# A change to a kernel

A Trainium2 kernel in Tile. Each change is traced through the code before it is run; then its result is given, and at the end why.

## The inputs

From the reference program:

~~~python
D_MODEL = 1024
BATCH = 1
SEQ = 1024
DEPTH = 2
CTX_LEN = 256
GRID_W = 64
MIX_WIDTH = D_MODEL
ATTN_HEADS = 4
ATTN_QK_DIM = 64
ATTN_V_DIM = 2 * ATTN_QK_DIM
Q_W = ATTN_HEADS * 2 * ATTN_QK_DIM
ATTN_WIDTH = ATTN_HEADS * ATTN_V_DIM
CONV_WIDTH = MIX_WIDTH - ATTN_WIDTH
CONV_GROUPS = 8
CONV_K = 3
K_OFF = Q_W
V_OFF = 2 * Q_W
B_OFF = V_OFF + ATTN_WIDTH
C_OFF = B_OFF + CONV_WIDTH
X_OFF = C_OFF + CONV_WIDTH
EVEN_IN = X_OFF + CONV_WIDTH
CHUNK = 128
CMLP_GROUPS = 4
CMLP_WIDTH = MIX_WIDTH
N_EXPERTS = 16
EXPERT_HIDDEN = D_MODEL
CAPACITY_FACTOR = 2
ROPE_THETA = 10000.0
NORM_EPS = 1e-6
Q_BLOCK = 128
N_EVEN = (DEPTH + 1) // 2
N_ODD = DEPTH // 2
kernel_name = "hybrid_diffattn_shortconv_chunkmlp_ecmoe_dit"
_first_inputs = setup_inputs
~~~

The reference program's inputs, by name, type and shape:

~~~text
x: float32 [1, 1024, 1024]
c: float32 [1, 1024]
ctx: float32 [1, 256, 1024]
c_ctx: float32 [1024]
w_mod: float32 [2, 1024, 6144]
b_mod: float32 [2, 6144]
norm1: float32 [2, 1024]
norm2: float32 [2, 1024]
even_w_in: float32 [1, 1024, 3072]
even_lambda: float32 [1, 4, 64]
even_subln: float32 [1, 128]
even_conv_w: float32 [1, 3, 512]
odd_w_in: float32 [1, 1024, 2048]
odd_v_norm: float32 [1, 1024]
odd_w_s: float32 [1, 4, 128, 128]
odd_b_s: float32 [1, 4, 128]
w_out: float32 [2, 1024, 1024]
w_router: float32 [2, 1024, 16]
w_gate: float32 [2, 16, 1024, 1024]
w_up: float32 [2, 16, 1024, 1024]
w_down: float32 [2, 16, 1024, 1024]
final_norm: float32 [1024]
~~~

## The kernel

This version passes the check below. Parts that the changes do not touch are left out, as marked.

~~~python
from contextlib import ExitStack
import concourse.bass as bass
import concourse.tile as tile
from concourse import mybir
F32 = mybir.dt.float32
F32R = mybir.dt.float32r
BF = mybir.dt.bfloat16
I32 = mybir.dt.int32
AF = mybir.ActivationFunctionType
OP = mybir.AluOpType
AX = mybir.AxisListType
PSUM = bass.MemoryType.PSUM
DRAM = bass.MemoryType.DRAM
P = 128
D = 1024
KC = 8
SEQ = 1024
NT = 8
CTX = 256
NCT = 2
HEADS = 4
NE = 16
CAP = 128
EPS = 1e-6
ARENA = 52 * 1024 - 64
SHAPES = {
    "sizes": (D, SEQ, CTX),
}
class Buf:
    def __init__(self, arena, off, words, ap):
        self.arena, self.off, self.words, self.ap = arena, off, words, ap
    def free(self):
        self.arena.release(self.off, self.words)
    def alias(self, shape, dt):
        return self.arena.view(self.off, shape, dt)
    def __getitem__(self, k):
        return self.ap[k]
class Arena:
    def __init__(self, nc, ctx, words):
        self.nc = nc
        self.base = (nc.sbuf_base + 63) // 64 * 64
        ctx.enter_context(nc.sbuf_tensor("arena", [P, words], F32))
        self.count = 0
        self.segs = [[0, words, 0]]
        self.clock = 0
        self.zone = {}
    def _find(self, words, lo, hi, at=False, pack=False):
        grid = min(words & -words, 1024)
        best = None
        segs = [[max(s, lo), min(s + n, hi), t] for s, n, t in self.segs if s < hi and s + n > lo]
        for i, (first, last, _) in enumerate(segs):
            for start in range(lo if at else (first + grid - 1) // grid * grid, last, grid):
# ... lines 53 to 62 left out
    def words(shape, dt):
        n = 1
        for s in shape:
            n *= s
        return n, ((n if dt != BF else (n + 1) // 2) + 15) // 16 * 16
    def room(self, shape, zone):
        return self._find(self.words(shape, F32)[1], *self.zone[zone]) is not None
    def alloc(self, shape, dt=F32, zone="work", at=None, pack=False):
        n, words = self.words(shape, dt)
        if zone == "work" and words <= 64:
            zone = "tiny"
        if at is not None:
            best = self._find(words, at, at + words, True)
        else:
            best = self._find(words, *self.zone[zone], pack=pack or zone in ("raw", "rows"))
        if best is None:
            raise RuntimeError(f"no room for {words} in {zone} {at} {self.zone.get(zone)}: {self.segs}")
        off = best[1]
        self._take(off, words)
        ap = self.view(off, shape, dt)
        return Buf(self, off, words, ap)
    def view(self, off, shape, dt):
        n, _ = self.words(shape, dt)
        self.count += 1
        t = self.nc.alloc_sbuf_tensor_at(f"buf{self.count}", [P, n], dt, offset=self.base + 4 * off)
        ap = t.ap()
        names = "abcd"[:len(shape)]
        if len(shape) > 1:
            ap = ap.rearrange(f"p ({' '.join(names)}) -> p {' '.join(names)}", **dict(zip(names, shape)))
        return ap
    def _take(self, off, words):
        out = []
        for s, n, t in self.segs:
            e = s + n
            if e <= off or s >= off + words:
                out.append([s, n, t])
                continue
            if s < off:
                out.append([s, off - s, t])
            if e > off + words:
                out.append([off + words, e - off - words, t])
        self.segs = out
    def release(self, off, words):
        self.clock += 1
        self.segs.append([off, words, self.clock])
        self.segs.sort()
class Net:
    def __init__(self, tc, ctx, a, out, manual=False):
# ... lines 111 to 113 left out
        ps = ctx.enter_context(tc.tile_pool(name="ps", bufs=1, space=PSUM))
        dr = ctx.enter_context(tc.tile_pool(name="dr", bufs=1, space=DRAM))
        self.A = Arena(self.nc, ctx, ARENA)
        self.PS = ps.tile([P, 8, 512], F32, name="psum")
        self.X = dr.tile([SEQ, D], F32, name="xbuf")
        self.H2 = dr.tile([SEQ, D], F32, name="h2buf")
        self.QD = dr.tile([NT, P, HEADS, 3, P], F32, name="qbuf")
        self.MD = dr.tile([NT, P, KC, 2, P], F32, name="mixbuf")
        self.MR = dr.tile([2, 4, D], F32, name="modrows")
        self.dbg = {}
    def bank(self, b, n=1):
        return self.PS[:, b:b + n, :].rearrange("p a b -> p (a b)")
    def split(self, hi, lo, src):
        self.nc.scalar.copy(hi, src)
        self.nc.vector.tensor_tensor(out=lo, in0=src, in1=hi.bitcast(F32), op=OP.subtract)
    def bcast_load(self, dst, src_row, n):
        self.nc.sync.dma_start(dst, bass.AP(tensor=src_row.tensor, offset=src_row.offset,
                                            ap=[[0, P], [1, n]]))
    def rsqrt(self, dst, ss, scale, n):
        nc, A = self.nc, self.A
# ... lines 134 to 144 left out
        for _ in range(3):
            if n == 1:
                nc.vector.scalar_tensor_tensor(t, dst, v, dst, op0=OP.mult, op1=OP.mult)
            else:
                nc.vector.tensor_tensor(out=t, in0=dst, in1=dst, op=OP.mult)
                nc.vector.tensor_tensor(out=t, in0=t, in1=v, op=OP.mult)
            nc.vector.scalar_tensor_tensor(dst, t, 1.5, dst, op0=OP.subtract, op1=OP.mult, reverse0=True)
        w.free()
    def constants(self):
        nc, A, a = self.nc, self.A, self.a
# ... lines 155 to 158 left out
        self.before = A.alloc([P], BF, zone="const")
        nc.vector.tensor_scalar(self.before.ap, ij.ap.bitcast(I32), 0.0, None, op0=OP.is_gt)
# ... lines 161 to 173 left out
        def put(r, n, ap):
            nc.sync.dma_start(rows[r:r + n, :], ap)
        put(0, 8, a["c"].rearrange("o (k p) -> (o k) p", p=P))
        put(8, 8, a["c_ctx"].rearrange("(k p) -> k p", p=P))
# ... lines 178 to 184 left out
        self.cols = A.alloc([P], zone="const")
        nc.scalar.copy(self.cols.ap, pt)
        rows.free()
        self.sc = A.alloc([2, KC], zone="const")
# ... lines 189 to 200 left out
        self.neglam = A.alloc([1], zone="const")
        nc.vector.tensor_tensor(out=self.neglam.ap, in0=e2[:, 1:2], in1=e2[:, 0:1], op=OP.subtract)
        nc.vector.tensor_scalar(self.neglam.ap, self.neglam.ap, -0.2, None, op0=OP.add)
        for b in (lam, pr, s2, e2):
            b.free()
    def first_mods(self):
        nc, A, a = self.nc, self.A, self.a
        acc = A.alloc([2 * D])
        rows = self.PS[0:1, 4:8, :]
        for k in range(KC):
            w = A.alloc([2 * D], zone="big")
            nc.sync.dma_start(w.ap, a["w_mod"][0, k * P:(k + 1) * P, 0:2 * D])
            if k == 0:
                nc.vector.tensor_scalar(acc.ap, w.ap, self.sc[:, 0, k:k + 1], None, op0=OP.mult)
# ... lines 215 to 222 left out
        row = A.alloc([2 * D])
        nc.scalar.copy(row[0:1, :], rows)
        pc = self.bank(3)[:, :16]
        for j in range(16):
# ... lines 227 to 229 left out
    def feature_cols(self, l, s, acc, bank=2):
        pc = self.bank(bank)[:, :16]
        for j in range(16):
            self.nc.tensor.matmul(pc[:, j:j + 1], acc[:, j * P:(j + 1) * P], self.onec.ap, start=True, stop=True)
        acc.free()
        self.finish_cols(l, s, pc)
    def finish_cols(self, l, s, pc):
        nc, A = self.nc, self.A
        m = A.alloc([16])
        nc.vector.tensor_tensor(out=m.ap, in0=pc, in1=self.cols[:, 48 + 16 * l:64 + 16 * l], op=OP.add)
        sh, sc = A.alloc([KC], zone="const"), A.alloc([KC], zone="const")
        nc.vector.tensor_copy(sh.ap, m[:, 0:8])
        nc.vector.scalar_tensor_tensor(sc.ap, m[:, 8:16], 1.0, self.cols[:, 16 + 8 * l:24 + 8 * l],
                                       op0=OP.add, op1=OP.mult)
        self.shift[l, s], self.scale[l, s] = sh, sc
        m.free()
    def late_mods(self, passes):
        nc, A, a = self.nc, self.A, self.a
        steps = [(l, c0, k, c) for l, c0 in passes for k in range(KC) for c in (0, D)]
        tiles, accs = {}, {}
        def fetch(i):
            if i >= len(steps):
                return
            l, c0, k, c = steps[i]
            w = A.alloc([D])
            nc.sync.dma_start(w.ap, a["w_mod"][l, k * P:(k + 1) * P, c0 + c:c0 + c + D])
            tiles[i] = w
        for i in range(2):
            fetch(i)
        for i, (l, c0, k, c) in enumerate(steps):
            if k == 0 and c == 0:
                acc = A.alloc([2 * D])
                if c0:
                    nc.vector.memset(acc.ap, 0.0)
                    nc.sync.dma_start(acc[0:1, :], a["b_mod"][l:l + 1, c0:c0 + 2 * D])
            fetch(i + 2)
            w = tiles.pop(i)
            if c0 == 0 and k == 0:
                nc.vector.tensor_scalar(acc[:, c:c + D], w.ap, self.sc[:, 0, k:k + 1], None, op0=OP.mult)
            else:
                nc.vector.scalar_tensor_tensor(acc[:, c:c + D], w.ap, self.sc[:, 0, k:k + 1], acc[:, c:c + D],
                                               op0=OP.mult, op1=OP.add)
            w.free()
            yield
            if k < KC - 1 or c == 0:
                continue
            if c0:
                for j in range(4):
                    pr = self.bank(7)[0:1, :]
                    nc.tensor.matmul(pr, self.onec.ap, acc[:, j * 512:(j + 1) * 512], start=True, stop=True)
                    row = A.alloc([512])
                    cols = slice((j % 2) * 512, (j % 2 + 1) * 512)
                    if c0 == 4 * D and j < 2:
                        g = A.alloc([512])
                        nc.sync.dma_start(g[0:1, :], a["norm2"][l:l + 1, cols])
                        nc.vector.scalar_tensor_tensor(row[0:1, :], pr, 1.0, g[0:1, :], op0=OP.add, op1=OP.mult)
                        g.free()
                    else:
                        nc.scalar.copy(row[0:1, :], pr)
                    nc.gpsimd.dma_start(self.MR[l:l + 1, (c0 - 2 * D) // D + j // 2, cols], row[0:1, :])
                    row.free()
                    yield
                acc.free()
            else:
                self.feature_cols(l, 0, acc, 7)
                yield
    def xn_tile(self, src, dst, banks):
        nc, A = self.nc, self.A
        x = A.alloc([D])
        nc.sync.dma_start(x.ap, src)
        sq = A.alloc([D])
        st = A.alloc([2])
        nc.scalar.activation(sq.ap, x.ap, AF.Square, accum_out=st[:, 0:1])
        self.rsqrt(st[:, 1:2], st[:, 0:1], 1.0 / D, 1)
        nc.vector.tensor_scalar(sq.ap, x.ap, st[:, 1:2], None, op0=OP.mult)
        pt = self.bank(banks, 2).rearrange("p (k n) -> p k n", k=KC)
        for k in range(KC):
            nc.tensor.transpose(pt[:, k, :], sq[:, k * P:(k + 1) * P], self.ident.ap)
        nc.scalar.copy(dst, pt)
        for b in (x, sq, st):
            b.free()
    def modulate(self, hi, lo, xn, scale, shift, n):
        nc, A = self.nc, self.A
        for k in range(KC):
            t = A.alloc([n])
            nc.scalar.activation(hi[:, k], xn[:, k], AF.Identity, bias=shift[:, k:k + 1], scale=scale[:, k:k + 1])
            nc.vector.tensor_scalar(t.ap, xn[:, k], scale[:, k:k + 1], shift[:, k:k + 1], op0=OP.mult, op1=OP.add)
            nc.vector.tensor_tensor(out=lo[:, k], in0=t.ap, in1=hi[:, k].bitcast(F32), op=OP.subtract)
            t.free()
    def conv_weights(self, cc):
        nc, A, a = self.nc, self.A, self.a
        w = {}
        for name, off in (("c", 2048), ("x", 2560), ("b", 1536)):
            raw = A.alloc([KC, P], zone="big")
            nc.sync.dma_start(raw.ap, a["even_w_in"][0].rearrange("(k p) n -> p k n", p=P)
                              [:, :, off + cc * P:off + (cc + 1) * P])
            hi, lo = A.alloc([KC, P], F32R, zone="big"), A.alloc([KC, P], F32R, zone="big")
            self.split(hi.ap, lo.ap, raw.ap)
            raw.free()
            w[name] = (hi, lo)
        return w
    def fmm(self, out, w, hT, n0, n):
        nc = self.nc
        (wh, wl), (hh, hl) = w, hT
        for k in range(KC):
            r = slice(n0, n0 + n)
            nc.tensor.matmul(out, wl[:, k, :], hh[:, k, r], start=(k == 0), stop=False)
            nc.tensor.matmul(out, wh[:, k, :], hl[:, k, r], start=False, stop=False)
            nc.tensor.matmul(out, wh[:, k, :], hh[:, k, r], start=False, stop=(k == KC - 1))
    def conv(self, cc, w, step):
        nc, A = self.nc, self.A
        bk = {"c": 0, "x": 2, "b": 4}
        for name in ("c", "x", "b"):
            for blk in range(2):
                self.fmm(self.bank(bk[name] + blk), w[name], self.hT, blk * 512, 512)
                step()
        gc = A.alloc([SEQ])
        nc.scalar.copy(gc.ap, self.bank(0, 2))
        u = A.alloc([SEQ])
        nc.vector.tensor_tensor(out=u.ap, in0=self.bank(2, 2), in1=gc.ap, op=OP.mult)
        y = gc
        cw = [self.cols[:, 32 + 4 * i + cc:33 + 4 * i + cc] for i in range(3)]
        nc.vector.tensor_scalar(y.ap, u.ap, cw[1], None, op0=OP.mult)
        nc.vector.scalar_tensor_tensor(y[:, 1:], u[:, :-1], cw[0], y[:, 1:], op0=OP.mult, op1=OP.add)
        nc.vector.scalar_tensor_tensor(y[:, :-1], u[:, 1:], cw[2], y[:, :-1], op0=OP.mult, op1=OP.add)
        nc.vector.tensor_tensor(out=y.ap, in0=self.bank(4, 2), in1=y.ap, op=OP.mult)
        m = A.alloc([2, SEQ], F32R)
        self.split(m[:, 0], m[:, 1], y.ap)
        for i in range(2):
            nc.gpsimd.dma_start(self.MD[:, :, HEADS + cc, i, :].rearrange("t p n -> p t n"),
                                m[:, i].bitcast(F32).rearrange("p (t n) -> p t n", t=NT))
        for b in (gc, u, m):
            b.free()
        for hi, lo in w.values():
            hi.free()
            lo.free()
    def head_weights(self, off, zone="big"):
        nc, A, a = self.nc, self.A, self.a
        raw = A.alloc([KC, P], zone=zone)
        nc.sync.dma_start(raw.ap, a["even_w_in"][0].rearrange("(k p) n -> p k n", p=P)[:, :, off:off + P])
        hi, lo = A.alloc([KC, P], F32R, zone=zone), A.alloc([KC, P], F32R, zone=zone)
        self.split(hi.ap, lo.ap, raw.ap)
        raw.free()
        return hi, lo
    def rope(self, dst, src, blk, scale):
        nc, A = self.nc, self.A
        r = slice(blk * 512, (blk + 1) * 512)
        kf = A.alloc([512])
        rot = A.alloc([512])
        nc.scalar.activation(kf.ap, src, AF.Copy, scale=scale)
        nc.vector.stream_shuffle(rot.ap, kf.ap, [(i + 16) % 32 for i in range(32)])
        nc.vector.tensor_tensor(out=rot.ap, in0=rot.ap, in1=self.sin[:, r], op=OP.mult)
        nc.vector.tensor_tensor(out=kf.ap, in0=kf.ap, in1=self.cos[:, r], op=OP.mult)
        nc.vector.tensor_tensor(out=dst, in0=kf.ap, in1=rot.ap, op=OP.add)
        kf.free()
        rot.free()
    def q_pass(self, h, w, step):
        nc, A = self.nc, self.A
        for blk in range(2):
            b = self.bank(2 * (h % 2) + blk)
            self.fmm(b, w, self.hT, blk * 512, 512)
            q = A.alloc([512])
            self.rope(q.ap, b, blk, 0.125)
            o = A.alloc([4, 3, P], F32R)
            q4 = q.ap.rearrange("p (t n) -> p t n", t=4)
            for m in range(2):
                s, d = slice(64 * m, 64 * m + 64), slice(64 - 64 * m, 128 - 64 * m)
                nc.scalar.copy(o[s, :, m, :], q4[s])
                nc.scalar.copy(o[d, :, m, :], q4[s])
                nc.vector.tensor_tensor(out=o[s, :, 2, :], in0=q4[s], in1=o[s, :, m, :].bitcast(F32), op=OP.subtract)
            nc.gpsimd.dma_start(self.QD[blk * 4:blk * 4 + 4, :, h].rearrange("t p i n -> p t i n"), o.ap.bitcast(F32))
            q.free()
            o.free()
            step()
        for x in w:
            x.free()
    def v_pass(self, w):
        nc = self.nc
        wh, wl = w
        for t in range(NT + NCT):
            hh, hl = self.hT if t < NT else self.cT
            r = slice((t % NT) * P, (t % NT + 1) * P)
            b = self.bank(4 + t % 2)
            for k in range(KC):
                nc.tensor.matmul(b, hl[:, k, r], wh[:, k, :], start=(k == 0), stop=False)
                nc.tensor.matmul(b, hh[:, k, r], wl[:, k, :], start=False, stop=False)
                nc.tensor.matmul(b, hh[:, k, r], wh[:, k, :], start=False, stop=(k == KC - 1))
            nc.scalar.copy(self.V[:, t, :], b)
    def k_pass(self, h, w):
        nc, A = self.nc, self.A
        kr = A.alloc([SEQ + CTX])
        for blk in range(2):
            b = self.bank(2 * (h % 2) + blk)
            self.fmm(b, w, self.hT, blk * 512, 512)
            self.rope(kr[:, blk * 512:(blk + 1) * 512], b, blk, 1.0)
        b = self.bank(4 + h % 2)[:, :CTX]
        self.fmm(b, w, self.cT, 0, CTX)
        nc.scalar.copy(kr[:, SEQ:], b)
        for m in range(2):
            s, d = slice(64 * m, 64 * m + 64), slice(64 - 64 * m, 128 - 64 * m)
            kt = self.kT[:, h, m, :]
            nc.scalar.copy(kt[s], kr[s, :])
            nc.vector.tensor_tensor(out=kt[d], in0=kr[s, :], in1=kt[s].bitcast(F32), op=OP.subtract)
        kr.free()
        for x in w:
            x.free()
    def layer0_mix(self):
        nc, A, a = self.nc, self.A, self.a
        A.zone["big"], A.zone["work"] = (20480, 38400), (38400, 49152)
        hh, hl = A.alloc([KC, SEQ], F32R, at=0), A.alloc([KC, SEQ], F32R, at=8192)
        ch, cl = A.alloc([KC, CTX], F32R, at=16384), A.alloc([KC, CTX], F32R, at=18432)
        self.cos, self.sin = A.alloc([SEQ], at=49152), A.alloc([SEQ], at=50176)
        self.hT, self.cT = (hh, hl), (ch, cl)
        xn_t, xn_c = hl.alias([KC, SEQ], F32), cl.alias([KC, CTX], F32)
        def xn(t):
            self.xn_tile(a["x"][0, t * P:(t + 1) * P, :], xn_t[:, :, t * P:(t + 1) * P], 0)
        self.first_mods()
        for t in range(4):
            xn(t)
        w = self.conv_weights(0)
        for t in range(4, 8):
            xn(t)
        for b in range(2):
            r = slice(b * 512, (b + 1) * 512)
            self.modulate(hh[:, :, r], hl[:, :, r], xn_t[:, :, r], self.scale[0, 0], self.shift[0, 0], 512)
        nc.sync.dma_start(self.cos.ap, a["rope_cos"])
        nc.sync.dma_start(self.sin.ap, a["rope_sin"])
        mods = self.late_mods(((0, 2 * D), (0, 4 * D), (1, 0)))
        def step(n):
            for _ in range(n):
                next(mods, None)
        for cc in range(4):
            wn = self.conv_weights(cc + 1) if cc < 3 else None
            self.conv(cc, w, lambda: step(2))
            w = wn
        self.V = A.alloc([NT + NCT, 512], at=20480)
        A.zone["big"] = (30720, 38400)
        qw = [self.head_weights(0)]
        for h in range(HEADS):
            if h < 3:
                qw.append(self.head_weights((h + 1) * P))
            self.q_pass(h, qw[h], lambda: step(1))
        for _ in mods:
            pass
        for t in range(NCT):
            self.xn_tile(a["ctx"][0, t * P:(t + 1) * P, :], xn_c[:, :, t * P:(t + 1) * P], 6)
        self.modulate(ch.ap, cl.ap, xn_c, self.scale[0, 1], self.shift[0, 1], CTX)
        A.zone["big"], A.zone["work"], A.zone["raw"] = (30720, 38912), (46080, 49152), (38912, 40960)
        vw = self.convert_block(*self.load_block(a["even_w_in"][0], 1024, 4))
        A.zone["big"] = (40960, 46080)
        kw = [self.head_weights(512)]
        self.v_pass(vw)
        for x in vw:
            x.free()
        self.kT = A.alloc([HEADS, 2, SEQ + CTX], F32R, at=30720)
        for h in range(HEADS):
            if h < 3:
                kw.append(self.head_weights(512 + (h + 1) * P))
            self.k_pass(h, kw[h])
        for b in (hh, hl, ch, cl, self.cos, self.sin):
            b.free()
    def load_block(self, src, c0, nraw, zone="raw"):
        kk = KC // nraw
        raws = []
        def load(i):
            raw = self.A.alloc([kk, 512], zone=zone)
            self.nc.sync.dma_start(raw.ap, src.rearrange("(k p) n -> p k n", p=P)[:, i * kk:(i + 1) * kk, c0:c0 + 512])
            raws.append(raw)
        return load, raws, nraw
    def convert_block(self, load, raws, nraw):
        A = self.A
        hi, lo = (A.alloc([KC, 512], F32R, zone="big", pack=True) for _ in range(2))
        kk = KC // nraw
        for i in range(nraw):
            while len(raws) <= i:
                load(len(raws))
            self.split(hi[:, i * kk:(i + 1) * kk], lo[:, i * kk:(i + 1) * kk], raws[i].ap)
            raws[i].free()
        return hi, lo
    def attention(self):
        nc, A, a = self.nc, self.A, self.a
        NK = SEQ + CTX
        A.zone["work"], A.zone["raw"] = (0, 20480), (40960, 49152)
        blocks = [self.load_block(a["w_out"][0], 512 * n, 2) for n in range(2)]
        for load, _, n in blocks:
            for i in range(n):
                load(i)
        KB = ((0, 512), (512, 512), (1024, 256))
        units = [(t, h) for t in range(NT) for h in range(HEADS)]
        qts, st, osb = {}, {}, {}
        def load_q(t):
            q = A.alloc([HEADS, 3, P], F32R)
            nc.sync.dma_start(q.ap.bitcast(F32), self.QD[t])
            qts[t] = q
        def scores(u):
            t, h = units[u]
            if h == 0:
                if t + 1 < NT:
                    load_q(t + 1)
                st[t] = A.alloc([4, 4])
                osb[t] = A.alloc([HEADS, P])
            q = qts[t]
            p = A.alloc([2, NK])
            sm = A.alloc([4, 2])
            for m in range(2):
                S = self.bank(3 * m, 3)
                s = slice(64 * m, 64 * m + 64)
                for c0, n in KB:
                    nc.tensor.matmul(S[:, c0:c0 + n], q[:, h, m, :], self.kT[:, h, m, c0:c0 + n],
                                     start=True, stop=False)
                    nc.tensor.matmul(S[:, c0:c0 + n], q[s, h, 2, :], self.kT[s, h, m, c0:c0 + n],
                                     start=False, stop=True)
            for m in range(2):
                S = self.bank(3 * m, 3)[:, :NK]
                nc.vector.tensor_reduce(out=sm[:, 0, m:m + 1], in_=S, axis=AX.X, op=OP.max, negate=True)
                nc.scalar.activation(p[:, m], S, AF.Exp, bias=sm[:, 0, m:m + 1], accum_out=sm[:, 1, m:m + 1])
            return p, sm
        def values(u, p, sm):
            t, h = units[u]
            nc.vector.reciprocal(sm[:, 2, :], sm[:, 1, :])
            nc.vector.tensor_copy(st[t][:, 0, h:h + 1], sm[:, 2, 0:1])
            nc.vector.tensor_scalar(sm[:, 3, 0:1], sm[:, 1, 0:1], sm[:, 2, 1:2], self.neglam.ap,
                                    op0=OP.mult, op1=OP.mult)
            nc.vector.scalar_tensor_tensor(p[:, 0], p[:, 1], sm[:, 3, 0:1], p[:, 0], op0=OP.mult, op1=OP.add)
            sm.free()
            aT = A.alloc([10, P])
            for g, n in ((0, 4), (4, 4), (8, 2)):
                b = self.bank(6 + (g // 4) % 2).rearrange("p (j n) -> p j n", n=P)[:, :n, :]
                for j in range(n):
                    nc.tensor.transpose(b[:, j, :], p[:, 0, (g + j) * P:(g + j + 1) * P], self.ident.ap)
                nc.scalar.copy(aT[:, g:g + n], b)
            p.free()
            o = self.bank(7)[:, :P]
            for j in range(10):
                r = slice(h * P, (h + 1) * P)
                nc.tensor.matmul(o, aT[:, j], self.V[:, j, r], start=(j == 0), stop=(j == 9))
            aT.free()
            nc.scalar.copy(osb[t][:, h, :], o)
            sq = A.alloc([P])
            nc.scalar.activation(sq.ap, o, AF.Square, accum_out=st[t][:, 1, h:h + 1])
            sq.free()
            if h == 0 and t:
                finish(t - 1)
        def finish(t):
            s, o = st[t], osb[t]
            nc.vector.tensor_tensor(out=s[:, 1], in0=s[:, 1], in1=s[:, 0], op=OP.mult)
            nc.vector.tensor_tensor(out=s[:, 1], in0=s[:, 1], in1=s[:, 0], op=OP.mult)
            self.rsqrt(s[:, 2], s[:, 1], 1.0 / P, 4)
            nc.vector.tensor_tensor(out=s[:, 2], in0=s[:, 2], in1=s[:, 0], op=OP.mult)
            for h in range(HEADS):
                nc.vector.tensor_scalar(o[:, h], o[:, h], s[:, 2, h:h + 1], None, op0=OP.mult)
            b = self.bank(6).rearrange("p (j n) -> p j n", n=P)
            for h in range(HEADS):
                nc.tensor.transpose(b[:, h, :], o[:, h, :], self.ident.ap)
            y = A.alloc([HEADS, P])
            nc.vector.tensor_scalar(y.ap, b, self.subln.ap, None, op0=OP.mult)
            m = A.alloc([HEADS, 2, P], F32R)
            self.split(m[:, :, 0, :], m[:, :, 1, :], y.ap)
            nc.gpsimd.dma_start(self.MD[t, :, 0:HEADS], m.ap.bitcast(F32))
            for x in (y, m, s, o, qts[t]):
                x.free()
        load_q(0)
        prev = None
        for u in range(len(units)):
            p = scores(u)
            if prev is not None:
                values(u - 1, *prev)
            prev = p
        values(len(units) - 1, *prev)
        finish(NT - 1)
        self.V.free()
        self.kT.free()
        A.zone["big"], A.zone["work"], A.zone["ring"] = (20480, 36864), (0, 11264), (11264, 20480)
        A.zone["rows"] = (36864, 40960)
        return [self.convert_block(*b) for b in blocks]
    def project(self, l, mix, resid, w, dbg=None):
        nc, A, a = self.nc, self.A, self.a
        g1, sh2, a2 = (A.alloc([D], zone="rows") for _ in range(3))
        for i, b in ((0, g1), (1, sh2), (2, a2)):
            self.bcast_load(b.ap, self.MR[l, i], D)
        wr = A.alloc([KC, NE], zone="rows")
        nc.sync.dma_start(wr.ap, a["w_router"][l].rearrange("(k p) n -> p k n", p=P))
        self.probs = A.alloc([NT, NE], zone="const")
        pl = self.bank(6)[:, :NT * NE].rearrange("p (t n) -> p t n", t=NT)
        def router(t, h2):
            pt = self.bank(4, 2).rearrange("p (k n) -> p k n", k=KC)
            for k in range(KC):
                nc.tensor.transpose(pt[:, k, :], h2[:, k * P:(k + 1) * P], self.ident.ap)
            hT = A.alloc([KC, P])
            nc.scalar.copy(hT.ap, pt)
            for k in range(KC):
                nc.tensor.matmul(pl[:, t, :], hT[:, k, :], wr[:, k, :], start=(k == 0), stop=(k == KC - 1))
            nc.scalar.copy(self.probs[:, t, :], pl[:, t, :])
            hT.free()
            h2.free()
        prev = None
        for t in range(NT):
            self.pump()
            mh, ml, done = mix(t)
            x = A.alloc([D])
            nc.sync.dma_start(x.ap, resid(t))
            b = 2 * (t % 2)
            for k in range(KC):
                for n in range(2):
                    wh, wl = w[n]
                    o = self.bank(b + n)
                    nc.tensor.matmul(o, ml[:, k], wh[:, k], start=(k == 0), stop=False)
                    nc.tensor.matmul(o, mh[:, k], wh[:, k], start=False, stop=False)
                    nc.tensor.matmul(o, mh[:, k], wl[:, k], start=False, stop=(k == KC - 1))
            done()
            if prev is not None:
                router(*prev)
            y = A.alloc([D])
            nc.vector.tensor_tensor(out=y.ap, in0=self.bank(b, 2), in1=g1.ap, op=OP.mult)
            nc.vector.tensor_tensor(out=x.ap, in0=x.ap, in1=y.ap, op=OP.add)
            nc.gpsimd.dma_start(self.X[t * P:(t + 1) * P, :], x.ap)
            st = A.alloc([2])
            nc.scalar.activation(y.ap, x.ap, AF.Square, accum_out=st[:, 0:1])
            self.rsqrt(st[:, 1:2], st[:, 0:1], 1.0 / D, 1)
            h2 = A.alloc([D])
            nc.vector.scalar_tensor_tensor(h2.ap, x.ap, st[:, 1:2], a2.ap, op0=OP.mult, op1=OP.mult)
            nc.vector.tensor_tensor(out=h2.ap, in0=h2.ap, in1=sh2.ap, op=OP.add)
            nc.gpsimd.dma_start(self.H2[t * P:(t + 1) * P, :], h2.ap)
            prev = (t, h2)
            for z in (x, y, st):
                z.free()
        router(*prev)
        for b in (g1, sh2, a2, wr):
            b.free()
        for pair in w:
            for x in pair:
                x.free()
    def merge(self, lanes, src, last):
        nc, A = self.nc, self.A
        up = A.alloc([P])
        nc.vector.tensor_copy(up[0:lanes, :], src[lanes:2 * lanes, :])
        x = A.alloc([P])
        nc.vector.tensor_tensor(out=x[0:lanes, :], in0=src[0:lanes, :], in1=up[0:lanes, ::-1], op=OP.max)
        up.free()
        src.free()
        if last:
            return x
        d = 64
        while d:
            y = A.alloc([P])
            xv = x[0:lanes, :].rearrange("p (g s d) -> p g s d", s=2, d=d)
            yv = y[0:lanes, :].rearrange("p (g s d) -> p g s d", s=2, d=d)
            nc.vector.tensor_tensor(out=yv[:, :, 0], in0=xv[:, :, 0], in1=xv[:, :, 1], op=OP.max)
            nc.vector.tensor_tensor(out=yv[:, :, 1], in0=xv[:, :, 0], in1=xv[:, :, 1], op=OP.min)
            x.free()
            x = y
            d //= 2
        return x
    def route(self):
        nc, A = self.nc, self.A
        pr = self.probs
        mx = A.alloc([NT])
        bc = lambda b: b[:, :, None].to_broadcast([P, NT, NE])
        nc.vector.tensor_reduce(out=mx.ap, in_=pr.ap, axis=AX.X, op=OP.max)
        nc.vector.tensor_tensor(out=pr.ap, in0=pr.ap, in1=bc(mx), op=OP.subtract)
        nc.scalar.activation(pr.ap, pr.ap, AF.Exp)
        nc.vector.tensor_reduce(out=mx.ap, in_=pr.ap, axis=AX.X, op=OP.add)
        nc.vector.reciprocal(mx.ap, mx.ap)
        nc.vector.tensor_tensor(out=pr.ap, in0=pr.ap, in1=bc(mx), op=OP.mult)
        mx.free()
        flat = pr.ap.rearrange("p t n -> p (t n)")
        pt = self.bank(7)[:, :P]
        nc.tensor.transpose(pt, flat, self.ident.ap)
        src = A.alloc([P])
        nc.vector.tensor_copy(src.ap, pt)
        srt = A.alloc([P])
        for r in range(16):
            s = srt[:, r * 8:(r + 1) * 8]
            nc.vector.max(s, src.ap)
            if r < 15:
                nc.vector.match_replace(out=src.ap, in_to_replace=s, in_values=src.ap, imm_value=-1.0)
        src.free()
        x = self.merge(64, srt, False)
        x = self.merge(32, x, False)
        up = A.alloc([P])
        sh = A.alloc([P])
        nc.vector.tensor_copy(up[0:32, :], x[0:32, :])
        nc.vector.stream_shuffle(sh[0:32, :], up[0:32, :], [(i + 16) % 32 for i in range(32)])
        nc.vector.tensor_tensor(out=up[0:16, :], in0=x[0:16, :], in1=sh[0:16, ::-1], op=OP.max)
        thr = A.alloc([1])
        nc.vector.tensor_reduce(out=thr[0:16, :], in_=up[0:16, :], axis=AX.X, op=OP.min)
        x.free()
        sh.free()
        up.free()
        pb = self.bank(7)[:, :NE]
        nc.tensor.transpose(pb, thr[0:16, :].to_broadcast([NE, P]), self.ident[0:NE, 0:NE])
        tb = A.alloc([NE])
        nc.vector.tensor_copy(tb.ap, pb)
        thr.free()
        tbb = tb[:, None, :].to_broadcast([P, NT, NE])
        ge = A.alloc([2, NT, NE], BF)
        nc.vector.tensor_tensor(out=ge[:, 0], in0=pr.ap, in1=tbb, op=OP.is_gt)
        nc.vector.tensor_tensor(out=ge[:, 1], in0=pr.ap, in1=tbb, op=OP.is_equal)
        tb.free()
        acc = A.alloc([2, NT + 1, NE], BF)
        nc.vector.memset(acc[:, :, 0], 0.0)
        for t in range(NT):
            nc.vector.tensor_tensor(out=acc[:, :, t + 1], in0=acc[:, :, t], in1=ge[:, :, t], op=OP.add)
        pc = self.bank(7)[:, :256].rearrange("p (i n) -> p i n", i=2)
        pn = self.bank(6)[:, :16]
        for i in range(2):
            nc.tensor.matmul(pc[:, i], self.before.ap, ge[:, i].rearrange("p t n -> p (t n)"), start=True, stop=False)
            nc.tensor.matmul(pc[:, i], self.ones.ap, acc[:, i, 0:NT].rearrange("p t n -> p (t n)"),
                             start=False, stop=True)
        nc.tensor.matmul(pn, self.ones.ap, acc[:, 0, NT], start=True, stop=True)
        need = A.alloc([NE])
        nc.vector.tensor_scalar(need.ap, pn, -1.0, float(CAP), op0=OP.mult, op1=OP.add)
        w = A.alloc([2, NT, NE])
        nb = need[:, None, :].to_broadcast([P, NT, NE])
        ce = pc[:, 1].rearrange("p (t n) -> p t n", t=NT)
        cg = pc[:, 0].rearrange("p (t n) -> p t n", t=NT)
        nc.vector.tensor_tensor(out=w[:, 0], in0=ce, in1=nb, op=OP.is_lt)
        nc.vector.tensor_tensor(out=w[:, 0], in0=w[:, 0], in1=ge[:, 1], op=OP.mult)
        nc.vector.tensor_tensor(out=w[:, 0], in0=w[:, 0], in1=ge[:, 0], op=OP.add)
        nc.vector.tensor_tensor(out=w[:, 1], in0=ce, in1=nb, op=OP.min)
        nc.vector.tensor_tensor(out=w[:, 1], in0=cg, in1=w[:, 1], op=OP.add)
        nc.vector.scalar_tensor_tensor(w[:, 1], w[:, 1], 1.0, w[:, 0], op0=OP.add, op1=OP.mult)
        self.slot = A.alloc([NT, NE], zone="const")
        nc.vector.tensor_scalar(self.slot.ap, w[:, 1], -1.0, None, op0=OP.add)
        for b in (w, need, ge, acc):
            b.free()
        self.aux = A.alloc([NT, NE, 6], BF, zone="const")
# ... lines 757 to 761 left out
        nc.vector.tensor_copy(x[:, :, :, 2], pr.ap)
        nc.vector.tensor_tensor(out=r.ap, in0=pr.ap, in1=x[:, :, :, 2], op=OP.subtract)
        nc.vector.tensor_copy(x[:, :, :, 3], r.ap)
        nc.vector.tensor_tensor(out=r.ap, in0=r.ap, in1=x[:, :, :, 3], op=OP.subtract)
        nc.vector.tensor_copy(x[:, :, :, 4], r.ap)
        r.free()
    def start_stream(self, l):
        nc, A, a = self.nc, self.A, self.a
# ... lines 770 to 778 left out
        def pump():
            while stream and A.room([2, D], "ring"):
                e, m, i = stream.pop(0)
                raw = A.alloc([2, D], zone="ring")
                nc.sync.dma_start(raw.ap, a[m][l, e, i * 256:(i + 1) * 256, :].rearrange("(j p) n -> p j n", p=P))
                raws[e, m, i] = raw
        self.pump = pump
    def moe(self, l):
        nc, A, a = self.nc, self.A, self.a
# ... lines 788 to 790 left out
        G, XT, H = {}, {}, {}
# ... lines 792 to 810 left out
        def to_cols(src):
            hi, lo = A.alloc([KC, P], F32R), A.alloc([KC, P], F32R)
            for g in range(2):
                b = self.bank(6 + g).rearrange("p (j n) -> p j n", n=P)
                for j in range(4):
                    k = 4 * g + j
                    nc.tensor.transpose(b[:, j, :], src[:, k * P:(k + 1) * P], self.ident.ap)
                self.split(hi[:, 4 * g:4 * g + 4], lo[:, 4 * g:4 * g + 4], b)
            return hi, lo
        def product(e, m, x, banks, mid=None):
            xh, xl = x
            for i in range(4):
                pump()
                raw = raws.pop((e, m, i))
                hi, lo = A.alloc([2, D], F32R, zone="big"), A.alloc([2, D], F32R, zone="big")
                self.split(hi.ap, lo.ap, raw.ap)
                raw.free()
                for j in range(2):
                    k = 2 * i + j
                    for st, wt, first, last in ((xl, hi, k == 0, False), (xh, hi, False, False),
                                                (xh, lo, False, k == KC - 1)):
                        for n in range(2):
                            nc.tensor.matmul(self.bank(banks + n), st[:, k], wt[:, j, n * 512:(n + 1) * 512],
                                             start=first, stop=last)
                hi.free()
                lo.free()
                if i == 1 and mid:
                    mid()
        def gate(e, mid=None):
            product(e, "w_gate", XT[e], 4, mid)
            s = A.alloc([D])
            nc.scalar.activation(s.ap, self.bank(4, 2), AF.Silu)
            H[e] = s
        def up(e, mid=None):
            product(e, "w_up", XT[e], 2, mid)
            s = H[e]
            nc.vector.scalar_tensor_tensor(s.ap, s.ap, G[e][1].ap, self.bank(2, 2), op0=OP.mult, op1=OP.mult)
            for b in XT.pop(e):
                b.free()
        def turn(e):
            s = H[e]
            H[e] = to_cols(s.ap)
            s.free()
        def down(e):
            product(e, "w_down", H[e], 0)
            for b in H.pop(e):
                b.free()
            xg, val, idx = G.pop(e)
            y = A.alloc([D])
            nc.vector.tensor_tensor(out=y.ap, in0=self.bank(0, 2), in1=g2.ap, op=OP.mult)
            nc.gpsimd.indirect_dma_start(out=self.X,
                                         out_offset=bass.IndirectOffsetOnAxis(ap=idx.ap.bitcast(I32)[:, :1], axis=0),
                                         in_=y.ap, in_offset=None, compute_op=OP.add)
            for b in (y, val, idx):
                b.free()
        def cols(e):
            XT[e] = to_cols(G[e][0].ap)
            G[e][0].free()
        def ahead(e):
            def f():
                if e < NE:
                    cols(e)
                if e + 1 < NE:
                    prep(e + 1)
            return f
# ... lines 876 to 881 left out
            def nxt(e=e):
                if e + 2 < NE:
                    prep(e + 2)
                if e + 1 < NE:
                    cols(e + 1)
# ... lines 887 to 894 left out
    def layer1_mix(self):
        nc, A, a = self.nc, self.A, self.a
        hh, hl = A.alloc([KC, SEQ], F32R, at=0), A.alloc([KC, SEQ], F32R, at=8192)
        A.zone["big"], A.zone["work"], A.zone["raw"] = (16384, 32768), (43008, 51200), (40960, 43008)
        def block(src, c0):
            return self.convert_block(*self.load_block(src, c0, 4))
        xn_t = hl.alias([KC, SEQ], F32)
        win = a["odd_w_in"][0]
        w = block(win, D)
        for t in range(NT):
            self.xn_tile(self.X[t * P:(t + 1) * P, :], xn_t[:, :, t * P:(t + 1) * P], 2 * (t % 2))
            if t % 4 == 3:
                r = slice((t - 3) * P, (t + 1) * P)
                self.modulate(hh[:, :, r], hl[:, :, r], xn_t[:, :, r], self.scale[1, 0],
                              self.shift[1, 0], 512)
        vn = A.alloc([D])
        self.bcast_load(vn.ap, a["odd_v_norm"], D)
        ws = A.alloc([4, P])
        nc.sync.dma_start(ws.ap, a["odd_w_s"][0].rearrange("g i j -> i g j"))
        bs = A.alloc([P])
        nc.sync.dma_start(bs[0:4, :], a["odd_b_s"][0])
        wsT = A.alloc([2, 4, P], F32R)
        pt = self.bank(7).rearrange("p (g n) -> p g n", n=P)
# ... lines 918 to 921 left out
        nc.tensor.transpose(pt[:, 0, 0:4], bs[0:4, :], self.ident[0:4, 0:4])
        nc.scalar.copy(bsT.ap, pt[:, 0, 0:4])
        ws.free()
        bs.free()
        V = A.alloc([NT, D], at=32768)
        def tok(t, w, b):
            wh, wl = w
            r = slice(t * P, (t + 1) * P)
            for k in range(KC):
                nc.tensor.matmul(b, hl[:, k, r], wh[:, k, :], start=(k == 0), stop=False)
                nc.tensor.matmul(b, hh[:, k, r], wl[:, k, :], start=False, stop=False)
                nc.tensor.matmul(b, hh[:, k, r], wh[:, k, :], start=False, stop=(k == KC - 1))
        def spatial(t, vh, vl):
            o = self.bank(4, 2)
            for g in range(4):
                r = slice(g * 256, (g + 1) * 256)
                nc.tensor.matmul(o[:, r], wsT[:, 1, g], vh[:, r], start=True, stop=False)
                nc.tensor.matmul(o[:, r], wsT[:, 0, g], vl[:, r], start=False, stop=False)
                nc.tensor.matmul(o[:, r], wsT[:, 0, g], vh[:, r], start=False, stop=True)
                nc.scalar.activation(V[:, t, r], o[:, r], AF.Identity, bias=bsT[:, g:g + 1])
            vh.free()
            vl.free()
        n = 0
        prev = None
        for half in range(2):
            wn = block(win, D + 512) if half == 0 else block(win, 0)
            for t in range(NT):
                b = self.bank(n % 4)
                n += 1
                tok(t, w, b)
                r = slice(half * 512, (half + 1) * 512)
                nc.scalar.activation(V[:, t, r], b, AF.Gelu)
                if half == 1:
# ... lines 955 to 970 left out
        def turn(t):
            b = self.bank(4, 2).rearrange("p (k n) -> p k n", k=KC)
            for k in range(KC):
                nc.tensor.transpose(b[:, k, :], V[:, t, k * P:(k + 1) * P], self.ident.ap)
            r = slice(t * P, (t + 1) * P)
            self.split(hh[:, :, r], hl[:, :, r], b)
        prev2 = None
        for half in range(2):
# ... lines 979 to 986 left out
            for t in range(NT):
                b = self.bank(n % 4)
                n += 1
                tok(t, w, b)
                r = slice(half * 512, (half + 1) * 512)
                u = A.alloc([512])
                nc.scalar.activation(u.ap, b, AF.Gelu)
# ... lines 994 to 1008 left out
    def final(self):
        nc, A, a = self.nc, self.A, self.a
        fn = A.alloc([D])
        self.bcast_load(fn.ap, a["final_norm"], D)
        for t in range(NT):
            x = A.alloc([D])
            nc.sync.dma_start(x.ap, self.X[t * P:(t + 1) * P, :])
            sq, st = A.alloc([D]), A.alloc([2])
            nc.scalar.activation(sq.ap, x.ap, AF.Square, accum_out=st[:, 0:1])
            self.rsqrt(st[:, 1:2], st[:, 0:1], 1.0 / D, 1)
            nc.vector.scalar_tensor_tensor(x.ap, x.ap, st[:, 1:2], fn.ap, op0=OP.mult, op1=OP.mult)
            nc.sync.dma_start(self.out[0, t * P:(t + 1) * P, :], x.ap)
            for b in (x, sq, st):
                b.free()
        fn.free()
    def run(self):
        nc, A, a = self.nc, self.A, self.a
        A.zone.update(const=(51200, 52736), tiny=(52736, ARENA), work=(38400, 49152))
# ... lines 1027 to 1029 left out
        def mix0(t):
            m = A.alloc([KC, 2, P], F32R)
            nc.sync.dma_start(m.ap.bitcast(F32), self.MD[t])
            return m[:, :, 0], m[:, :, 1], m.free
        self.start_stream(0)
# ... lines 1035 to 1039 left out
        def mix1(t):
            r = slice(t * P, (t + 1) * P)
            return hh[:, :, r], hl[:, :, r], lambda: None
        A.zone["rows"], A.zone["ring"], A.zone["work"] = (32768, 36864), (36864, 45056), (45056, 51200)
# ... lines 1044 to 1051 left out
_INS = ["x", "c", "ctx", "c_ctx", "w_mod", "b_mod", "norm1", "norm2", "even_w_in", "even_lambda", "even_subln",
        "even_conv_w", "odd_w_in", "odd_v_norm", "odd_w_s", "odd_b_s", "w_out", "w_router", "w_gate", "w_up",
        "w_down", "final_norm"]
def _rope_tables():
    import numpy as np
    inv = np.float32(1.0) / (np.float32(10000.0) ** (np.arange(0, 32, 2, dtype=np.float32) / np.float32(32)))
    pos = np.arange(SEQ)
    ang_r = (pos // 64).astype(np.float32)[:, None] * inv
    ang_c = (pos % 64).astype(np.float32)[:, None] * inv
    ang = np.concatenate([ang_r, ang_r, ang_c, ang_c], axis=-1)
    sign = np.where((np.arange(64) % 32) < 16, -1.0, 1.0).astype(np.float32)
    cos = np.cos(ang.astype(np.float64)).astype(np.float32)
    sin = np.sin(ang.astype(np.float64)).astype(np.float32) * sign
    two = lambda z: np.ascontiguousarray(np.concatenate([z, z], axis=1).T)
    return two(cos), two(sin)
def kernel(**inputs):
# ... lines 1068 to 1075 left out
    for name, v in arrays.items():
        args[name] = nc.dram_tensor(f"in_{name}_dram", v.shape, mybir.dt.from_np(v.dtype), kind="ExternalInput").ap()
        feed[f"in_{name}_dram"] = v
    out = nc.dram_tensor("out_0_dram", (1, SEQ, D), F32, kind="ExternalOutput").ap()
# ... lines 1080 to 1085 left out
~~~

## The check

Each version is built for the chip and then run in the instruction-level simulator with its race detector on. The run must end, and the outputs must be finite and agree with the reference within bounds. A version can fail by a data race, a semaphore race, a deadlock, NaN or inf, wrong values, a read of memory that it has not written, or a refusal by the build. The simulator fills memory that was never written with NaN and refuses most reads of bytes that still belong to an earlier tile. Tile gives a tile its slot at its first write; tiles of one tag take their slots in the order in which the code first writes them, while other ready work may be reordered; a deadlock over slots is found when the kernel is built. The race detector takes semaphore waits and drains, with what follows from them, as order. Queue order serves between TensorE's matmuls and transposes, except in the row-tile case below; on another engine it does not order a compute instruction's write after an earlier compute instruction's read, whatever the distance. It also counts as data races, when nothing orders them, two engines on one PSUM bank and 32-partition quadrant, reads included; two matmuls from different row tiles of one tiling mode into one bank and quadrant; and two Pool instructions in which different Q7 cores both read or both write the same 16 partitions, the cores being counted from each operand's start partition. A wait on an engine's compute instruction covers its earlier compute instructions. Most reads of SBUF or PSUM bytes last written under another tensor's name are refused, padding included.

## Change 1, to the kernel above

~~~diff
--- before.py
+++ after.py
@@ -426,10 +426,16 @@
         self.fmm(b, w, self.cT, 0, CTX)
         nc.scalar.copy(kr[:, SEQ:], b)
         for m in range(2):
-            s, d = slice(64 * m, 64 * m + 64), slice(64 - 64 * m, 128 - 64 * m)
+            s = slice(64 * m, 64 * m + 64)
             kt = self.kT[:, h, m, :]
-            nc.scalar.copy(kt[s], kr[s, :])
-            nc.vector.tensor_tensor(out=kt[d], in0=kr[s, :], in1=kt[s].bitcast(F32), op=OP.subtract)
+            nc.scalar.copy(kt[0:64], kr[s, :])
+            hi = kt
+            if m:
+                hi = A.alloc([SEQ + CTX], F32R)
+                nc.scalar.copy(hi[s, :], kr[s, :])
+            nc.vector.tensor_tensor(out=kt[64:128], in0=kr[s, :], in1=hi[s, :].bitcast(F32), op=OP.subtract)
+            if m:
+                hi.free()
         kr.free()
         for x in w:
             x.free()
@@ -514,12 +520,13 @@
         for load, _, n in blocks:
             for i in range(n):
                 load(i)
-        KB = ((0, 512), (512, 512), (1024, 256))
+        KB = (((0, 512), (512, 512), (1024, 256)), ((0, 256), (256, 512), (768, 512)))
         units = [(t, h) for t in range(NT) for h in range(HEADS)]
         qts, st, osb = {}, {}, {}
         def load_q(t):
-            q = A.alloc([HEADS, 3, P], F32R)
-            nc.sync.dma_start(q.ap.bitcast(F32), self.QD[t])
+            q = A.alloc([HEADS, 4, P], F32R)
+            nc.sync.dma_start(q[:, :, 0:3].bitcast(F32), self.QD[t])
+            nc.sync.dma_start(q[0:64, :, 3].bitcast(F32), self.QD[t, 64:128, :, 2])
             qts[t] = q
         def scores(u):
             t, h = units[u]
@@ -532,15 +539,14 @@
             p = A.alloc([2, NK])
             sm = A.alloc([4, 2])
             for m in range(2):
-                S = self.bank(3 * m, 3)
-                s = slice(64 * m, 64 * m + 64)
-                for c0, n in KB:
+                S = self.bank(0, 5)[:, m * NK:(m + 1) * NK]
+                for c0, n in KB[m]:
                     nc.tensor.matmul(S[:, c0:c0 + n], q[:, h, m, :], self.kT[:, h, m, c0:c0 + n],
                                      start=True, stop=False)
-                    nc.tensor.matmul(S[:, c0:c0 + n], q[s, h, 2, :], self.kT[s, h, m, c0:c0 + n],
+                    nc.tensor.matmul(S[:, c0:c0 + n], q[0:64, h, 2 + m, :], self.kT[0:64, h, m, c0:c0 + n],
                                      start=False, stop=True)
             for m in range(2):
-                S = self.bank(3 * m, 3)[:, :NK]
+                S = self.bank(0, 5)[:, m * NK:(m + 1) * NK]
                 nc.vector.tensor_reduce(out=sm[:, 0, m:m + 1], in_=S, axis=AX.X, op=OP.max, negate=True)
                 nc.scalar.activation(p[:, m], S, AF.Exp, bias=sm[:, 0, m:m + 1], accum_out=sm[:, 1, m:m + 1])
             return p, sm
@@ -554,12 +560,12 @@
             sm.free()
             aT = A.alloc([10, P])
             for g, n in ((0, 4), (4, 4), (8, 2)):
-                b = self.bank(6 + (g // 4) % 2).rearrange("p (j n) -> p j n", n=P)[:, :n, :]
+                b = self.bank(5 + (g // 4) % 2).rearrange("p (j n) -> p j n", n=P)[:, :n, :]
                 for j in range(n):
                     nc.tensor.transpose(b[:, j, :], p[:, 0, (g + j) * P:(g + j + 1) * P], self.ident.ap)
                 nc.scalar.copy(aT[:, g:g + n], b)
             p.free()
-            o = self.bank(7)[:, :P]
+            o = self.bank(6 + (u % 2))[:, :P]
             for j in range(10):
                 r = slice(h * P, (h + 1) * P)
                 nc.tensor.matmul(o, aT[:, j], self.V[:, j, r], start=(j == 0), stop=(j == 9))
@@ -578,7 +584,7 @@
             nc.vector.tensor_tensor(out=s[:, 2], in0=s[:, 2], in1=s[:, 0], op=OP.mult)
             for h in range(HEADS):
                 nc.vector.tensor_scalar(o[:, h], o[:, h], s[:, 2, h:h + 1], None, op0=OP.mult)
-            b = self.bank(6).rearrange("p (j n) -> p j n", n=P)
+            b = self.bank(7).rearrange("p (j n) -> p j n", n=P)
             for h in range(HEADS):
                 nc.tensor.transpose(b[:, h, :], o[:, h, :], self.ident.ap)
             y = A.alloc([HEADS, P])
~~~

### Trace

1. The hunks in order.
- `k_pass`: the high part of K goes to `kt[0:64]` and the low part to `kt[64:128]` for both m. For m=1 a new 1280-word work buffer `hi` is written on partitions 64:128.
- `KB` becomes one list per m. `q` grows to `[HEADS, 4, P]`, filled by two DMAs.
- `scores`: S is `bank(0, 5)[:, m*NK:(m+1)*NK]`. The second matmul uses partitions 0:64 and slot `2 + m`. The softmax reads the same new views.
- `values`: transposes move to banks 5, 6, 5, and `o` moves to bank `6 + u % 2`.
- `finish`: transposes move to bank 7.

2. `k_pass` values. For m=0, s=0:64: `kt[0:64]` = hi(kr[0:64]), `hi = kt`, and `kt[64:128]` = kr[0:64] − kt[0:64]. For m=1, s=64:128: `kt[0:64]` = hi(kr[64:128]), and the new `hi[64:128]` holds the same rounding. The subtract then reads `kr[64:128]` and `hi[64:128]`, both starting at partition 64, so the same-start rule for two SBUF inputs is met. `hi[s, :]` is written by the scalar copy under its own name before the subtract reads it. All 128 partitions of `kt` are written.

3. `k_pass` space. The work zone is (46080, 49152), 3072 words. `kr` takes 1280 words on a grid of 256. `kf` and `rot` take 512 each and are freed inside `rope`. At the new allocation only `kr` is live, leaving 1792 words for a request of 1280. That fits in one piece only if `kr` starts at offset 0, 256, 1280, 1536 or 1792 of the zone. The choice is made in `_find`, lines left out. The freed `hi` also shifts the release clocks for h=1..3, so the fit cannot be settled from the printed lines.

4. `q` contents. `q_pass` writes slot m with q_m high on both halves, and slot 2 with q_0 low on 0:64 and q_1 low on 64:128. The first DMA fills slots 0:3 on all partitions. The second moves `QD[t, 64:128, :, 2]`, shape [64, 4, 128], into `q[0:64, :, 3]`. `q[64:128, :, 3]` is never written, and the only read of slot 3 is `q[0:64, h, 3, :]`. The first matmul gives qhi·khi + qhi·klo over 128 partitions, and the second adds qlo·khi from `kT[0:64]`. The three terms match the old ones.

5. Attention work zone, 20480 words. `q` goes from 1536 to 2048 words. `load_q(t + 1)` runs in `scores` at h=0, and `finish(t - 1)` runs in `values` of unit (t,0), after `scores` of (t,1). Three q buffers are live: 6144. Two `p`: 5120. Two `osb`: 1024. With `aT` 1280, the peak is near 13600 words, well under the zone.

6. Bank map of the scores, NK=1280. m=0 covers columns 0..1280: chunks 0:512 (bank 0), 512:1024 (bank 1), 1024:1280 (bank 2, first half). m=1 starts at 1280: (0,256) is 1280:1536 (bank 2, second half), (256,512) is 1536:2048 (bank 3), (768,512) is 2048:2560 (bank 4). Each matmul stays inside one bank, and 256+512+512 = 1280 keys are covered.

7. Does the `start=True` at 1280:1536 spoil m=0's chunk in bank 2? The Trainium skill, "PSUM — Partial Sum Buffer", states that a first matmul clears the written-bits of the bank, not the data. The group at 1024:1280 has already ended with `stop=True`, and nothing accumulates there afterwards. The m=1 group sets its own bits, then adds. The data survive.

8. Row tiles. Every K=64 matmul now starts at partition 0, so the two half-height writers of bank 2 come from the same row tile. The K=128 matmul is of the other tiling mode. The check lets queue order serve between these, so TensorE against TensorE closes.

9. Bank 2 between VectorE and ScalarE. PSUM is the pool tile `self.PS`, and Tile serializes any same-bank pair of two engines within one tensor. For u=0 the traced order is reduce m=0 (banks 0-2), Exp m=0 (banks 0-2), reduce m=1 (banks 2-4), Exp m=1 (banks 2-4). Is the read-against-read pair Exp m=0 and reduce m=1 ordered? The columns are disjoint, 1024:1280 against 1280:1536, and no data dependence links them. The check counts such a pair as a race unless a wait exists. The bank tracker covers any same-bank pair of two engines, so reduce m=1 waits on Exp m=0. Reduce m=0 waits on the m=1 matmuls into bank 2 by the same rule.

10. Next unit. In `scores(1)` the matmul into 1024:1280 follows Exp m=0 of unit 0 by overlap, and it shares bank 2 with reduce and Exp m=1 of unit 0 at disjoint columns. This is a TensorE write against other engines' reads in one bank, serialized by the same tracker. All these edges point backwards in trace order, so no cycle forms. Unit 31 behaves alike.

11. `values`, even u (0, 16, 30). g=0 uses bank 5, g=4 bank 6, g=8 bank 5 since (8//4)%2 = 0. `o` is bank 6, columns 0:128. The copy `aT[:, 4:8]` reads bank 6 before the `o` group; the first matmul overwrites bytes that copy read, and j=4 reads its output, so both are tracked. No transpose lies inside the ten-matmul group, so its bits stay set. The g=8 transposes overwrite bank 5 after the copy into `aT[:, 0:4]`, an overlapping write after read. For odd u (1, 31), `o` is bank 7, untouched by these transposes.

12. `finish`. It runs in `values` with h=0, u=4t, even, so `o` is in bank 6 while `finish` uses bank 7. The previous user of bank 7 is `o` of u=4t−1, read by the scalar copy and the Square on columns 0:128, which transpose h=0 overwrites. The next user, `o` of u=4t+1, overwrites columns read by the `tensor_scalar` into `y`. The last call follows u=31 on bank 7 in the same way. Each is an overlapping access on the tracked tile.

13. Weighing. The operands, layout and sums match the old result, and no unwritten byte is read. The riskiest new access is the VectorE reduce of m=1 on bank 2 beside the ScalarE Exp of m=0, closed by `self.PS = ps.tile([P, 8, 512], ...)` being one tracked tile. The second risk is room for `hi` in the 3072-word zone, which is possible but not shown to fail. The forecast is a pass.

Verdict before the run: it passes the check (chance of passing: 66 in 100).

### Result

The version passed the check.

## Why change 1 passed

A near version failed with a data race:

~~~text
PsumBankConflict: PSUM bank conflict (core 0): PE WRITE(psum_60) and the earlier PE WRITE(psum_60) both use PSUM bank 2, partitions 0-31, and nothing orders them: the earlier instruction is PE instruction #1471 and engine PE is only synchronized with PE instructions through #1441. PSUM collision: two Tensor Engine matmuls from different row tiles (stationary operands at SBUF partitions 0 and 64, tiling mode 64x128) write the same PSUM bank quadrant (partitions 0-127 and 0-127) without ordering. The PE array runs different row tiles of one tiling mode concurrently; on trn2 this is NRT error 1004 (PSUM_COLLISION) at 4 or more fp32 columns per matmul and silently wrong sums at 1-2 columns.
[cut]
~~~

From that version to this one:

~~~diff
--- before.py
+++ after.py
@@ -427,8 +427,14 @@
         nc.scalar.copy(kr[:, SEQ:], b)
         for m in range(2):
-            s, d = slice(64 * m, 64 * m + 64), slice(64 - 64 * m, 128 - 64 * m)
+            s = slice(64 * m, 64 * m + 64)
             kt = self.kT[:, h, m, :]
-            nc.scalar.copy(kt[s], kr[s, :])
-            nc.vector.tensor_tensor(out=kt[d], in0=kr[s, :], in1=kt[s].bitcast(F32), op=OP.subtract)
+            nc.scalar.copy(kt[0:64], kr[s, :])
+            hi = kt
+            if m:
+                hi = A.alloc([SEQ + CTX], F32R)
+                nc.scalar.copy(hi[s, :], kr[s, :])
+            nc.vector.tensor_tensor(out=kt[64:128], in0=kr[s, :], in1=hi[s, :].bitcast(F32), op=OP.subtract)
+            if m:
+                hi.free()
         kr.free()
         for x in w:
@@ -519,6 +525,7 @@
         qts, st, osb = {}, {}, {}
         def load_q(t):
-            q = A.alloc([HEADS, 3, P], F32R)
-            nc.sync.dma_start(q.ap.bitcast(F32), self.QD[t])
+            q = A.alloc([HEADS, 4, P], F32R)
+            nc.sync.dma_start(q[:, :, 0:3].bitcast(F32), self.QD[t])
+            nc.sync.dma_start(q[0:64, :, 3].bitcast(F32), self.QD[t, 64:128, :, 2])
             qts[t] = q
         def scores(u):
@@ -534,9 +541,8 @@
             for m in range(2):
                 S = self.bank(0, 5)[:, m * NK:(m + 1) * NK]
-                s = slice(64 * m, 64 * m + 64)
                 for c0, n in KB[m]:
                     nc.tensor.matmul(S[:, c0:c0 + n], q[:, h, m, :], self.kT[:, h, m, c0:c0 + n],
                                      start=True, stop=False)
-                    nc.tensor.matmul(S[:, c0:c0 + n], q[s, h, 2, :], self.kT[s, h, m, c0:c0 + n],
+                    nc.tensor.matmul(S[:, c0:c0 + n], q[0:64, h, 2 + m, :], self.kT[0:64, h, m, c0:c0 + n],
                                      start=False, stop=True)
             for m in range(2):
~~~

The weak place is PSUM bank 2. With `S = self.bank(0, 5)[:, m * NK:(m + 1) * NK]`, m=0 writes columns 1024:1280 and m=1 writes 1280:1536, both in bank 2. The earlier kernel kept them apart with `self.bank(3 * m, 3)`: banks 0-2 and 3-5.

The rule is in the message and in the Trainium skill, "PSUM — Partial Sum Buffer", which agree: matmuls from different row tiles of one tiling mode must not write one bank and quadrant unordered. Queue order does not serve there.

The near version read `q[s, h, 2, :]` with `s = slice(64 * m, 64 * m + 64)`, so its 64-row matmuls started at partitions 0 and 64, as the message says. The pair is likely the second matmul of m=0's chunk `(1024, 256)` and of m=1's chunk `(0, 256)`.

This version reads `q[0:64, h, 2 + m, :]` and `self.kT[0:64, h, m, c0:c0 + n]`, so both come from one row tile. Two edits supply the operands: `nc.scalar.copy(kt[0:64], kr[s, :])` puts the high part of K on 0:64 for both m, and the second DMA moves `self.QD[t, 64:128, :, 2]` into `q[0:64, :, 3]`. On a chip: not run.

The trace in hindsight. The forecast was right. Step 8 decided it, on the bank map of step 6. Step 13 ranked the VectorE and ScalarE reads of bank 2 as riskiest; the near run points to the row-tile pair instead.

Step 3 is false in "only if `kr` starts at offset 0, 256, 1280, 1536 or 1792": offset 512 also fits, since `kr` ends at 1792 and 1792 + 1280 = 3072.

Step 3 depended on the left-out lines of `_find`; the build shows that `hi` found room. Steps 9 and 10 rested on Tile ordering two engines on one bank at disjoint columns; the race detector reported nothing there, which settles it for the simulator.

To carry over. When two score regions are packed so that they share a PSUM bank, list the start partition of the operands of every 64-row matmul that writes that bank. Where they are of one tiling mode and write one quadrant, they must come from one row tile or be ordered by a wait or an explicit drain, since TensorE queue order does not serve across row tiles there.
